# A change to a kernel

A Trainium2 kernel in Tile. Each change is traced through the code before it is run; then its result is given, and at the end why.

## The inputs

From the reference program:

~~~python
D_MODEL = 2048
BATCH = 1
SEQ = 256
DEPTH = 2
GRID_W = 64
A_HEAD_DIM = 128
A_WIDTH = D_MODEL // 2
A_HEADS = A_WIDTH // A_HEAD_DIM
HGRN_CHUNK = 64
B_WIDTH = D_MODEL // 2
B_GROUP_DIM = 128
B_GROUPS = B_WIDTH // B_GROUP_DIM
B_CHUNK = 128
IN0_COLS = 5 * A_WIDTH + 2 * B_WIDTH
MIX0_WIDTH = A_WIDTH + B_WIDTH
C_HEAD_DIM = 128
C_Q_HEADS = D_MODEL // C_HEAD_DIM
C_KV_HEADS = C_Q_HEADS // 4
C_GROUP = C_Q_HEADS // C_KV_HEADS
C_Q_BLOCK = 128
ROPE_THETA = 10000.0
IN1_COLS = (C_Q_HEADS + 2 * C_KV_HEADS) * C_HEAD_DIM
MIX1_WIDTH = C_Q_HEADS * C_HEAD_DIM
D_FF = 5632
CONV_W = 3
N_EVEN = (DEPTH + 1) // 2
N_ODD = DEPTH // 2
ALPHA = (2.0 * DEPTH) ** 0.25
BETA = (8.0 * DEPTH) ** -0.25
LN_EPS = 1e-5
RMS_EPS = 1e-6
kernel_name = 'hybrid_hgrn2_gmlp_axialgqa_convffn_deepnorm'
_drawn_inputs = setup_inputs
def setup_inputs(seed: int = 0) -> dict:
    key = jax.random.key(seed)
    ks = jax.random.split(key, 24)
    f32 = jnp.float32
    def nrm(k, shape, scale):
        return jax.random.normal(k, shape, f32) * scale
    return {
        'x': nrm(ks[0], (BATCH, SEQ, D_MODEL), 1.0),
        'w_in_ab': nrm(ks[1], (N_EVEN, D_MODEL, IN0_COLS), D_MODEL ** -0.5),
        'hgrn_lb_table': nrm(ks[2], (DEPTH + 1, A_WIDTH), 0.1),
        'hgrn_norm_g': 1.0 + nrm(ks[3], (N_EVEN, A_WIDTH), 0.02),
        'gmlp_ln_g': 1.0 + nrm(ks[4], (N_EVEN, B_WIDTH), 0.02),
        'gmlp_ln_b': nrm(ks[5], (N_EVEN, B_WIDTH), 0.02),
        'gmlp_ws': nrm(ks[6], (N_EVEN, B_GROUPS, B_CHUNK, B_CHUNK), B_CHUNK ** -0.5),
        'gmlp_bias': 1.0 + nrm(ks[7], (N_EVEN, B_GROUPS, B_CHUNK), 0.02),
        'w_out_ab': nrm(ks[8], (N_EVEN, MIX0_WIDTH, D_MODEL), BETA * MIX0_WIDTH ** -0.5),
        'w_in_attn': nrm(ks[9], (N_ODD, D_MODEL, IN1_COLS), D_MODEL ** -0.5),
        'q_norm_g': 1.0 + nrm(ks[10], (N_ODD, C_HEAD_DIM), 0.02),
        'k_norm_g': 1.0 + nrm(ks[11], (N_ODD, C_HEAD_DIM), 0.02),
        'w_out_attn': nrm(ks[12], (N_ODD, MIX1_WIDTH, D_MODEL), BETA * MIX1_WIDTH ** -0.5),
        'ffn_up': nrm(ks[13], (DEPTH, D_MODEL, 2 * D_FF), D_MODEL ** -0.5),
        'ffn_conv_w': nrm(ks[14], (DEPTH, CONV_W, 2 * D_FF), CONV_W ** -0.5),
        'ffn_conv_b': nrm(ks[15], (DEPTH, 2 * D_FF), 0.02),
        'ffn_down': nrm(ks[16], (DEPTH, D_FF, D_MODEL), BETA * D_FF ** -0.5),
        'ln1_g': 1.0 + nrm(ks[17], (DEPTH, D_MODEL), 0.02),
        'ln1_b': nrm(ks[18], (DEPTH, D_MODEL), 0.02),
        'ln2_g': 1.0 + nrm(ks[19], (DEPTH, D_MODEL), 0.02),
        'ln2_b': nrm(ks[20], (DEPTH, D_MODEL), 0.02),
    }
def setup_inputs(seed=0):
    import zlib
    import numpy as np
    out = dict(_drawn_inputs(seed))
    spreads = {}
    factors = {'hgrn_lb_table': 5.983,
     'hgrn_norm_g': 8.0,
     'gmlp_ln_g': 8.0,
     'gmlp_ln_b': 8.0,
     'gmlp_bias': 8.0,
     'q_norm_g': 8.0,
     'k_norm_g': 8.0,
     'ffn_conv_b': 6.744}
    for name, (base, spread) in spreads.items():
        noise = np.random.default_rng([zlib.crc32(name.encode()), seed]).standard_normal(out[name].shape)
        drawn = base * np.exp(spread * noise) if base else spread * noise
        out[name] = __import__('jax').numpy.asarray(drawn.astype(out[name].dtype))
    for name, factor in factors.items():
        out[name] = (out[name] * factor).astype(out[name].dtype)
    return out
~~~

## The kernel

This version passes the check below. Parts that the changes do not touch are left out, as marked.

~~~python
import math
from contextlib import ExitStack
import concourse.bass as bass
import concourse.tile as tile
from concourse import mybir
from concourse._compat import with_exitstack
F32 = mybir.dt.float32
F32R = mybir.dt.float32r
I32 = mybir.dt.int32
AF = mybir.ActivationFunctionType
ALU = mybir.AluOpType
AX = mybir.AxisListType
P = 128
T = 256
D = 2048
KT = D // P
DFF = 5632
NUP = DFF // 256
NH = 8
ALPHA = 4.0 ** 0.25
# ... lines 21 to 26 stand in the diff
def trunk_kernel(
    ctx: ExitStack,
    tc: tile.TileContext,
    x_tok: bass.AP,
    x_fm: bass.AP,
    w_in0: bass.AP,
    w_out0: bass.AP,
    w_in1: bass.AP,
    w_out1: bass.AP,
    w_up: bass.AP,
    w_down: bass.AP,
    conv: bass.AP,
    ln_rows: bass.AP,
    small: bass.AP,
    gm_rows: bass.AP,
    gm_bias: bass.AP,
    gm_ws: bass.AP,
    qk_rows: bass.AP,
    ident_d: bass.AP,
    masks_d: bass.AP,
    rope_d: bass.AP,
    out: bass.AP,
):
    nc = tc.nc
    PS = bass.MemoryType.PSUM
    cst = ctx.enter_context(tc.tile_pool(name="cst", bufs=1))
    wst = ctx.enter_context(tc.tile_pool(name="wst", bufs=4))
    whl = ctx.enter_context(tc.tile_pool(name="whl", bufs=4))
    tiny = ctx.enter_context(tc.tile_pool(name="tiny", bufs=2))
    psp = ctx.enter_context(tc.tile_pool(name="psp", bufs=8, space=PS))
    xh = cst.tile([P, KT, T], F32R, name="xh")
    xl = cst.tile([P, KT, T], F32R, name="xl")
    xt = cst.tile([P, 2, D], F32, name="xt")
    row_g = cst.tile([P, D], F32, name="row_g")
    row_b = cst.tile([P, D], F32, name="row_b")
    ident = cst.tile([P, P], F32, name="ident")
    stats = cst.tile([P, 2, 4, 6], F32, name="stats")
    ln_eps = cst.tile([P, 1], F32, name="ln_eps")
    rms_eps = cst.tile([P, 1], F32, name="rms_eps")
    cv = cst.tile([P, NUP, 2, 2, 4], F32, name="cv")
    def bank():
        return psp.tile([P, 512], F32, name="ps")
# ... lines 69 to 78 stand in the diff
    def mm3(o, ah, al, bh, bl, start, stop):
        nc.tensor.matmul(o, ah, bh, start=start, stop=False, skip_group_check=True)
        nc.tensor.matmul(o, ah, bl, start=False, stop=False, skip_group_check=True)
        nc.tensor.matmul(o, al, bh, start=False, stop=stop, skip_group_check=True)
# ... lines 83 to 94 stand in the diff
    def fm_block(w, act, nkb):
        ps = [bank(), bank()]
        for kb in range(nkb):
            h, l = wtile(w[kb])
            for j in range(2):
                k = 2 * kb + j
                ah, al = act(k)
                for c in range(4):
                    o = ps[c // 2][:, (c % 2) * T:(c % 2 + 1) * T]
# ... lines 104 to 135 stand in the diff
        shape = list(v.shape)
        t = tiny.tile(shape, F32, name="nt%d" % shape[-1])
        nc.scalar.activation(t, v, AF.Ln)
        nc.scalar.activation(r, t, AF.Exp, scale=-0.5)
        nc.vector.tensor_mul(t, r, r)
# ... lines 141 to 150 stand in the diff
        nb = tiny.tile([P, 1], F32, name="nb")
        nc.vector.bn_aggr(mv, stats[:, tt])
# ... lines 153 to 195 stand in the diff
            blocks = {}
            def evac(b, ps):
                c = ev.tile([P, 4, T], F32, name="c")
                for i in range(4):
                    h = ps[i // 2][:, (i % 2) * T:(i % 2 + 1) * T]
                    prm = cv[:, b, i // 2, i % 2]
                    nc.scalar.activation(c[:, i], h, AF.Identity, bias=prm[:, 3:4], scale=prm[:, 1:2])
                    nc.vector.scalar_tensor_tensor(c[:, i, 1:T], h[:, 0:T - 1], prm[:, 0:1], c[:, i, 1:T], ALU.mult, ALU.add)
                    nc.vector.scalar_tensor_tensor(c[:, i, 0:T - 1], h[:, 1:T], prm[:, 2:3], c[:, i, 0:T - 1], ALU.mult, ALU.add)
                nc.scalar.activation(c[:, 0:2], c[:, 0:2], AF.Silu)
                nc.gpsimd.tensor_mul(c[:, 0:2], c[:, 0:2], c[:, 2:4])
                ah = actp.tile([P, 2, T], F32R, name="ah")
                al = actp.tile([P, 2, T], F32R, name="al")
                split(ah, al, c[:, 0:2])
                blocks[b] = (ah, al)
# ... lines 211 to 229 stand in the diff
        mixp = st0.enter_context(tc.tile_pool(name="mixp", bufs=1))
        mh = mixp.tile([P, KT, T], F32R, name="mh")
        ml = mixp.tile([P, KT, T], F32R, name="ml")
        def m_act(k):
            return mh[:, k], ml[:, k]
        with ExitStack() as st1:
            gp = st1.enter_context(tc.tile_pool(name="gp", bufs=1))
            c0 = st1.enter_context(tc.tile_pool(name="c0", bufs=1))
            ones = c0.tile([P, P], F32, name="ones")
            msk = c0.tile([P, 2, P], I32, name="msk")
            sm0 = c0.tile([P, 2 * T], F32, name="sm0")
            sm1 = c0.tile([P, 2 * T], F32, name="sm1")
            cm = [sm0, sm1]
            sc0 = c0.tile([P, 2 * T], F32, name="sc0")
            sc1 = c0.tile([P, 2 * T], F32, name="sc1")
            sc = [sc0, sc1]
            smal = c0.tile([P, 32], F32, name="smal")
            lb = c0.tile([P, NH], F32, name="lb")
            oml = c0.tile([P, NH], F32, name="oml")
            gmw = c0.tile([P, NH, P], F32, name="gmw")
# ... lines 250 to 258 stand in the diff
                    nc.vector.memset(cm[d].rearrange("p (n c) -> p n c", c=64)[:, :, d * 63:d * 63 + 1], 0.0)
                    nc.vector.memset(sc[d], 0.0)
                tb = smal[:, 0:24].rearrange("p (j h) -> p j h", j=3)
                e3 = c0.tile([P, 3, NH], F32, name="e3")
                nc.vector.tensor_max(lb, tb[:, 0], tb[:, 1])
                nc.vector.tensor_max(lb, lb, tb[:, 2])
                for j in range(3):
                    nc.vector.tensor_sub(e3[:, j], tb[:, j], lb)
                nc.scalar.activation(e3, e3, AF.Exp)
                nc.vector.tensor_add(oml, e3[:, 0], e3[:, 1])
                nc.vector.tensor_add(oml, oml, e3[:, 2])
                nc.vector.reciprocal(oml, oml)
# ... lines 271 to 282 stand in the diff
                for tt in range(2):
                    nc.scalar.copy(t[:, tt], ps[tt])
                iv[c] = t
            def q_evac(p, ps):
                q = gp.tile([P, 512], F32, name="q", bufs=1)
                gs = gp.tile([P, 512], F32, name="gs", bufs=2)
                nc.scalar.copy(q, ps[0])
                nc.scalar.activation(gs, ps[1], AF.Sigmoid)
                for i in range(2):
                    cs = slice(i * T, i * T + T)
                    h = 2 * p + i
                    nc.vector.scalar_tensor_tensor(gs[:, cs], ps[1][:, cs], ng[:, h:h + 1], gs[:, cs], ALU.mult, ALU.mult)
                return q, gs
            def f_evac(p, ps, q):
                res = []
                for d in range(2):
# ... lines 299 to 304 stand in the diff
                    tcl = gp.tile([P, 512], F32, name="tcl", bufs=2)
                    td = gp.tile([P, 512], F32, name="td", bufs=2)
                    tk = gp.tile([P, 512], F32, name="tk", bufs=1)
                    dec = gp.tile([P, 8], F32, name="dec", bufs=4)
                    for i in range(2):
                        h = 2 * p + i
                        cs = slice(i * T, i * T + T)
                        nc.vector.tensor_scalar(ta[:, cs], ta[:, cs], oml[:, h:h + 1], lb[:, h:h + 1], ALU.mult, ALU.add)
                    nc.gpsimd.tensor_scalar(tk, ta, -1.0, 1.0, ALU.mult, ALU.add)
                    nc.scalar.activation(ta, ta, AF.Ln)
                    if d == 0:
                        nc.vector.tensor_tensor_scan(tb, cm[0], ta, 0.0, ALU.mult, ALU.add)
                    else:
                        def rev(a):
                            return bass.AP(a.tensor, a.offset + 511, [list(a.ap[0]), [-1, 512]])
                        nc.vector.tensor_tensor_scan(rev(tb[:, 0:512]), rev(cm[1][:, 0:512]), rev(ta[:, 0:512]), 0.0, ALU.mult, ALU.add)
# ... lines 321 to 323 left out
                    last = 63 if d == 0 else 0
                    b_mid = _ap(tb[:, mid:mid + 1], [64, 8], [0, 64])
                    b_last = _ap(tb[:, last:last + 1], [64, 8], [0, 64])
                    nc.vector.tensor_sub(v3(ta), v3(tb), b_mid)
                    nc.vector.tensor_sub(v3(tcl), v3(tb), b_last)
                    nc.scalar.activation(td, ta, AF.Exp)
                    nc.scalar.activation(ta, ta, AF.Exp, scale=-1.0)
                    nc.scalar.activation(tb, tb, AF.Exp)
                    nc.scalar.activation(tcl, tcl, AF.Exp, scale=-1.0)
                    nc.vector.tensor_copy(dec, v3(tb)[:, :, last])
                    nc.vector.tensor_mul(td, td, q)
                    nc.vector.tensor_mul(ta, ta, tk)
                    nc.gpsimd.tensor_mul(tcl, tcl, tk)
                    nc.gpsimd.tensor_mul(tb, tb, q)
                    res[d] = (td, ta, tb, tcl, dec)
                return res
# ... lines 340 to 345 stand in the diff
                    for i in range(2):
                        for tt in range(2):
                            cs = slice(i * T + tt * P, i * T + tt * P + P)
                            mm(ps[:, cs], ke[:, cs], qe[:, cs], start=(i == 0 and tt == 0), stop=True)
# ... lines 350 to 357 stand in the diff
                    for d in range(2):
                        for tt in range(2):
                            c = (2 * d + tt) * P
# ... lines 361 to 367 stand in the diff
                    for d, n in ((0, 0), (0, 2), (1, 2), (0, 1), (1, 3), (1, 1)):
                        r = slice((n % 2) * 64, (n % 2) * 64 + 64)
                        a = len([key for key in at if key[1] % 2 == n % 2])
                        o = pk[n % 2][:, a * P:a * P + P]
                        at[d, n] = o
                        mm(o, kd[r, 2 * d + n // 2], v[r, n // 2, hc[i]:hc[i] + P], start=(a == 0), stop=True)
                    for d in range(2):
                        order = (0, 1, 2) if d == 0 else (3, 2, 1)
                        nc.scalar.copy(S[:, d, 0], at[d, order[0]])
                        for a in (1, 2):
                            nn = i * 4 + order[a]
# ... lines 379 to 385 stand in the diff
                    for tt in range(2):
                        cs = slice(i * T + tt * P, i * T + tt * P + P)
                        for d in range(2):
                            mm(po[:, cs], v[:, tt, vs], sc[d][:, cs], start=(i == 0 and tt == 0 and d == 0), stop=False)
                    for d in range(2):
                        for a in range(3):
                            n = a + 1 if d == 0 else 2 - a
                            cs = slice(i * T + n * 64, i * T + n * 64 + 64)
                            mm(po[:, cs], states[i][:, d, a], res[d][2][:, cs], start=False, stop=(d == 1 and a == 2))
                yield
                sq = gp.tile([P, 512], F32, name="sq", bufs=1)
# ... lines 397 to 405 stand in the diff
                nc.vector.scalar_tensor_tensor(nw, pm, rms_eps, nw, ALU.add, ALU.mult)
                nc.vector.tensor_scalar(nw, nw, -0.5, 1.5, ALU.mult, ALU.add)
                nc.gpsimd.tensor_mul(r0, r0, gs)
                nc.vector.tensor_mul(sq, po, nw)
                nc.vector.tensor_mul(sq, sq, r0)
                split(mh[:, 2 * p:2 * p + 2], ml[:, 2 * p:2 * p + 2], sq.rearrange("p (h t) -> p h t", h=2))
            def v_evac(c, ps):
                v = row_b.rearrange("p (a c) -> p a c", a=2)
                for tt in range(2):
                    nc.scalar.copy(v[:, tt, c * 512:c * 512 + 512], ps[tt])
                    nc.vector.bn_stats(stats[:, tt, c], v[:, tt, c * 512:c * 512 + 512])
# ... lines 417 to 422 stand in the diff
                    rs = tiny.tile([P, 1], F32, name="rs")
                    nc.vector.bn_aggr(mv, stats[:, tt, 0:2])
                    nc.vector.tensor_scalar(ve, mv[:, 1:2], LN_EPS, None, ALU.add)
                    rstd_of(rs, ve)
                    for c in range(2):
                        cs = slice(c * 512, c * 512 + 512)
# ... lines 429 to 435 stand in the diff
                        g = 2 * a + i
                        for tt in range(2):
                            c = (2 * i + tt) * P
                            mm(ps[:, c:c + P], v[:, tt, g * P:g * P + P], gmw[:, g], start=(i == 0 and tt == 0), stop=True)
                    s = gp.tile([P, 512], F32, name="ta" if a < 2 else "tb", bufs=2)
                    nc.vector.tensor_add(s.rearrange("p (g a t) -> p g a t", g=2, a=2),
                                         ps.rearrange("p (g a t) -> p g a t", g=2, a=2),
                                         _ap(gmb[:, 2 * a, 0:1], [P, 2], [0, 2], [1, P]))
                    sts.append(s)
                    yield
            def u_evac(c, ps):
                for b in range(2):
                    s = sts[2 * c + b]
                    k = NH + 4 * c + 2 * b
                    nc.vector.tensor_mul(s, s, ps[b])
                    split(mh[:, k:k + 2], ml[:, k:k + 2], s.rearrange("p (h t) -> p h t", h=2))
            order = ["I0", "Q0", "F0", "Q1", "F1", "Q2", "I1", "F2", "Q3", "F3", "V0", "V1", "U0", "U1"]
# ... lines 453 to 464 stand in the diff
                    consts2()
                if kind == "I":
                    i_evac(i, ps)
                elif kind == "Q":
                    qg[i] = q_evac(i, ps)
                elif kind == "F":
                    side.append(hgrn(i, f_evac(i, ps, qg[i][0]), qg[i][1]))
                elif kind == "V":
                    v_evac(i, ps)
                    if i == 1:
                        side.append(gmlp())
                else:
# ... lines 477 to 484 stand in the diff
        ml1 = mixp.tile([P, KT, T], F32R, name="ml1")
        def m1_act(k):
            return mh1[:, k], ml1[:, k]
        with ExitStack() as st1:
            ap = st1.enter_context(tc.tile_pool(name="ap", bufs=1))
            rope = ap.tile([P, 2, 2, P], F32, name="rope")
            rq = ap.tile([P, 2, 2, P], F32, name="rq")
            rk = ap.tile([P, 2, 2, P], F32, name="rk")
            kh = ap.tile([P, 4, T], F32R, name="kh")
# ... lines 494 to 505 stand in the diff
                t2 = ap.tile([P, 4, P], F32, name="t2", bufs=1)
                ss = tiny.tile([P, 4], F32, name="ss")
                rs = tiny.tile([P, 4], F32, name="rs4")
                pv = ps.rearrange("p (h d) -> p h d", h=4)
                nc.scalar.copy(q, pv)
                nc.scalar.activation(t1, pv, AF.Square)
                nc.vector.tensor_reduce(ss, t1, AX.X, ALU.add)
                nc.vector.tensor_scalar(ss, ss, 1.0 / P, RMS_EPS, ALU.mult, ALU.add)
                rstd_of(rs, ss)
                nc.vector.tensor_mul(q, q, _ap(rs[:, 0:1], [1, 4], [0, P]))
                nc.vector.tensor_mul(t1, q, _ap(tab[:, tt, 0, 0:1], [0, 4], [1, P]))
                for a in range(2):
                    nc.gpsimd.tensor_mul(_ap(t2[:, 0, 32 * a:32 * a + 1], [P, 4], [64, 2], [1, 32]),
# ... lines 519 to 524 stand in the diff
                ts = slice(tt * P, tt * P + P)
                split(oh[:, :, ts], ol[:, :, ts], pt.rearrange("p (h t) -> p h t", h=4))
            def attention(c, ps):
# ... lines 528 to 538 stand in the diff
                        mm3(pp[:, tt * T:tt * T + T], qh[:, i, ts], ql[:, i, ts], kh[:, c], kl[:, c],
                            start=(tt == 0), stop=True)
                    mx = tiny.tile([P, 2], F32, name="mx")
                    sm = tiny.tile([P, 2], F32, name="sm")
                    nc.vector.tensor_reduce(mx, pp.rearrange("p (a s) -> p a s", a=2), AX.X, ALU.max)
                    nc.vector.tensor_scalar(mx, mx, -scale, None, ALU.mult)
                    pr = ap.tile([P, 2, T], F32, name="pr", bufs=2)
                    for tt in range(2):
                        nc.scalar.activation(pr[:, tt], pp[:, tt * T:tt * T + T], AF.Exp,
                                             bias=mx[:, tt:tt + 1], scale=scale, accum_out=sm[:, tt:tt + 1])
# ... lines 549 to 581 stand in the diff
    return np.ascontiguousarray(w.reshape(k // 256, 2, 128, n // 512, 512).transpose(3, 0, 2, 1, 4))
def _layout(np, i):
    g = {k: np.asarray(v) for k, v in i.items()}
    d = {}
    x = g["x"][0]
    d["x_tok"] = x.reshape(2, 128, 2048)
    d["x_fm"] = x.T.reshape(16, 128, 256).transpose(1, 0, 2)
# ... lines 589 to 591 left out
    for name in _ORDER0:
        kind, n = name[0], int(name[1])
        if kind in "IUV":
            o = off[kind.lower()] + 512 * n
            cols.append(w[:, o:o + 512])
        else:
            for part in ("q", "g") if kind == "Q" else ("fw", "bw"):
                o = off[part] + 256 * n
                cols.append(w[:, o:o + 256])
    d["w_in0"] = _blocks(np, np.concatenate(cols, axis=1))
    d["w_out0"] = _blocks(np, g["w_out_ab"][0])
    w = g["w_in_attn"][0]
    d["w_in1"] = _blocks(np, np.concatenate([w[:, 2048:2560], w[:, 2560:3072], w[:, :2048]], axis=1))
    d["w_out1"] = _blocks(np, g["w_out_attn"][0])
    d["w_up"] = np.stack([
        _blocks(np, u.reshape(2048, 2, 22, 256).transpose(0, 2, 1, 3).reshape(2048, 11264)) for u in g["ffn_up"]])
    d["w_down"] = np.stack([_blocks(np, u) for u in g["ffn_down"]])
    cw = np.concatenate([g["ffn_conv_w"], g["ffn_conv_b"][:, None]], axis=1)
    d["conv"] = cw.reshape(2, 4, 2, 22, 2, 128).transpose(0, 5, 3, 2, 4, 1)
    d["ln_rows"] = np.stack([g["ln1_g"], g["ln1_b"], g["ln2_g"], g["ln2_b"]], axis=1)
    d["small"] = np.concatenate([g["hgrn_lb_table"].reshape(24, 128), g["hgrn_norm_g"].reshape(8, 128)], axis=0).T
    d["gm_rows"] = np.concatenate([g["gmlp_ln_g"], g["gmlp_ln_b"]], axis=0)
    d["gm_bias"] = g["gmlp_bias"].reshape(1, 1024)
    d["gm_ws"] = g["gmlp_ws"][0].transpose(2, 0, 1)
# ... lines 616 to 618 left out
    d["qk_rows"] = np.concatenate([qg, swap(qg), kg, swap(kg)])[None]
    d["ident"] = np.eye(128, dtype=np.float32)
# ... lines 621 to 629 left out
    d["rope"] = np.stack([cos, sin], axis=1).reshape(2, 128, 2, 128).transpose(1, 0, 2, 3).astype(np.float32)
    return {k: np.ascontiguousarray(v) for k, v in d.items()}
_INS = ["x_tok", "x_fm", "w_in0", "w_out0", "w_in1", "w_out1", "w_up", "w_down", "conv", "ln_rows", "small",
        "gm_rows", "gm_bias", "gm_ws", "qk_rows", "ident", "masks", "rope"]
def _build(data):
    import concourse.bacc as _bacc
    nc = _bacc.Bacc("TRN2", target_bir_lowering=False, num_devices=1)
    arrays, args = {}, []
    for name in _INS:
        a = data[name]
# ... lines 640 to 646 stand in the diff
    import numpy as _np
    from concourse.bass_utils import run_bass_kernel_spmd as _run
    nc, arrays = _build(_layout(_np, inputs))
    r = _run(nc, [arrays], core_ids=[0])
    return r.results[0]["out_0_dram"].reshape(1, 256, 2048)
~~~

## The check

Each version is built for the chip and then run in the instruction-level simulator with its race detector on. The run must end, and the outputs must be finite and agree with the reference within bounds. A version can fail by a data race, a semaphore race, a deadlock, NaN or inf, wrong values, a read of memory that it has not written, or a refusal by the build. The simulator fills memory that was never written with NaN and refuses most reads of bytes that still belong to an earlier tile. Tile gives a tile its slot at its first write; tiles of one tag take their slots in the order in which the code first writes them, while other ready work may be reordered; a deadlock over slots is found when the kernel is built.

## Change 1, to the kernel above

~~~diff
--- before.py
+++ after.py
@@ -21,6 +21,7 @@
 LN_EPS = 1e-5
 RMS_EPS = 1e-6
 ACT_BUFS = 12
+HOLD = 4
 def _ap(ap, *dims):
     return bass.AP(ap.tensor, ap.offset, [list(ap.ap[0])] + [list(d) for d in dims])
 @with_exitstack
@@ -69,10 +70,10 @@
     def split(h, l, src):
         nc.scalar.copy(h, src)
         nc.vector.tensor_sub(l, src, h.bitcast(F32))
-    def wtile(src):
+    def wtile(src, pool=None):
         s = wst.tile([P, 2, 512], F32, name="s")
-        h = whl.tile([P, 2, 512], F32R, name="h")
-        l = whl.tile([P, 2, 512], F32R, name="l")
+        h = (pool or whl).tile([P, 2, 512], F32R, name="h")
+        l = (pool or whl).tile([P, 2, 512], F32R, name="l")
         nc.sync.dma_start(s, src)
         split(h, l, s)
         return h, l
@@ -83,12 +84,16 @@
     def mm(o, a, b, start, stop):
         nc.tensor.matmul(o, a, b, start=start, stop=stop, skip_group_check=True)
     side = []
+    nxt_id = [0]
     def tick():
         if side:
             try:
                 next(side[0])
             except StopIteration:
                 side.pop(0)
+    def wait(n):
+        for _ in range(n):
+            yield
     def flush():
         while side:
             tick()
@@ -104,32 +109,27 @@
                     cs = slice(c * P, c * P + P)
                     mm3(o, h[:, j, cs], l[:, j, cs], ah, al,
                         start=(k == 0 and c % 2 == 0), stop=(k == 2 * nkb - 1))
-            tick()
+                tick()
         return ps
-    def tm_block(w, act, kbs, hold=0, done=None):
-        ps = [bank(), bank()]
-        n = len(kbs)
-        def part(i, hl, tt):
+    class TmBlock:
+        def __init__(self, w, act, kbs):
+            self.w, self.act, self.kbs, self.ps = w, act, kbs, [bank(), bank()]
+        def part(self, i, hl, tt):
+            n, ts = len(self.kbs), slice(tt * P, tt * P + P)
             for j in range(2):
-                ah, al = act(2 * kbs[i] + j)
-                ts = slice(tt * P, tt * P + P)
-                mm3(ps[tt], ah[:, ts], al[:, ts], hl[0][:, j], hl[1][:, j],
+                ah, al = self.act(2 * self.kbs[i] + j)
+                mm3(self.ps[tt], ah[:, ts], al[:, ts], hl[0][:, j], hl[1][:, j],
                     start=(i == 0 and j == 0), stop=(i == n - 1 and j == 1))
-        for i in range(n - hold):
-            hl = wtile(w[kbs[i]])
-            part(i, hl, 0)
-            part(i, hl, 1)
-            tick()
-        if hold:
-            hls = [wtile(w[kbs[i]]) for i in range(n - hold, n)]
-            for tt in range(2):
-                for i, hl in zip(range(n - hold, n), hls):
-                    part(i, hl, tt)
-                done(ps[tt], tt)
-        elif done is not None:
-            done(ps[0], 0)
-            done(ps[1], 1)
-        return ps
+        def both(self, lo, hi):
+            for i in range(lo, hi):
+                hl = wtile(self.w[self.kbs[i]])
+                self.part(i, hl, 0)
+                tick()
+                self.part(i, hl, 1)
+                tick()
+            return self
+    def tm_block(w, act, kbs):
+        return TmBlock(w, act, kbs).both(0, len(kbs)).ps
     def x_act(k):
         return xh[:, k], xl[:, k]
     def rstd_of(r, v):
@@ -141,10 +141,12 @@
         nc.vector.tensor_mul(t, t, v)
         nc.vector.tensor_scalar(t, t, -0.5, 1.5, ALU.mult, ALU.add)
         nc.vector.tensor_mul(r, r, t)
+    def load(dst, src):
+        tc.keep_in_program_order(nc.sync.dma_start(dst, src))
     def load_rows(layer, which):
         for dst, i in ((row_g, 2 * which), (row_b, 2 * which + 1)):
-            nc.sync.dma_start(dst, ln_rows[layer, i].partition_broadcast(P))
-    def ln_half(tt, final):
+            load(dst, ln_rows[layer, i].partition_broadcast(P))
+    def ln_stat(tt):
         mv = tiny.tile([P, 2], F32, name="mv")
         ve = tiny.tile([P, 1], F32, name="ve")
         rs = tiny.tile([P, 1], F32, name="rs")
@@ -153,43 +155,90 @@
         nc.vector.tensor_scalar(ve, mv[:, 1:2], LN_EPS, None, ALU.add)
         rstd_of(rs, ve)
         nc.vector.scalar_tensor_tensor(nb, mv[:, 0:1], -1.0, rs, ALU.mult, ALU.mult)
-        for q in range(4):
-            cs = slice(q * 512, q * 512 + 512)
-            z = xt[:, tt, cs]
-            if q % 2 == 0:
-                nc.vector.scalar_tensor_tensor(z, z, mv[:, 0:1], row_g[:, cs], ALU.subtract, ALU.mult)
-                nc.vector.scalar_tensor_tensor(z, z, rs, row_b[:, cs], ALU.mult, ALU.add)
-            else:
-                nc.scalar.activation(z, z, AF.Identity, bias=nb, scale=rs)
-                nc.gpsimd.tensor_mul(z, z, row_g[:, cs])
-                nc.gpsimd.tensor_add(z, z, row_b[:, cs])
-            if final:
-                nc.sync.dma_start(out[tt, :, cs], z)
-                continue
-            pt = bank()
-            for i in range(4):
-                nc.tensor.transpose(pt[:, i * P:i * P + P], xt[:, tt, q * 512 + i * P:q * 512 + i * P + P], ident)
-            ts = slice(tt * P, tt * P + P)
-            pv = pt.rearrange("p (k t) -> p k t", k=4)
-            split(xh[:, 4 * q:4 * q + 4, ts], xl[:, 4 * q:4 * q + 4, ts], pv)
-    def resid(n, last, scaled=True, final=False):
-        def done(ps, tt):
-            z = xt[:, tt, n * 512:n * 512 + 512]
-            if scaled:
-                nc.vector.scalar_tensor_tensor(z, z, ALPHA, ps, ALU.mult, ALU.add)
-            else:
-                nc.vector.tensor_add(z, z, ps)
-            if last:
-                nc.vector.bn_stats(stats[:, tt, n], z)
-                if n == 3:
-                    ln_half(tt, final)
-        return done
-    def out_proj(w, act, korder, layer):
-        for n in range(4):
-            tm_block(w[n], act, korder, hold=4 if n == 3 else 0, done=resid(n, True))
-    def ffn(layer, final):
+        return mv, rs, nb
+    def ln_norm(tt, q, st, on_dve, final):
+        mv, rs, nb = st
+        cs = slice(q * 512, q * 512 + 512)
+        z = xt[:, tt, cs]
+        if on_dve:
+            nc.vector.scalar_tensor_tensor(z, z, mv[:, 0:1], row_g[:, cs], ALU.subtract, ALU.mult)
+            nc.vector.scalar_tensor_tensor(z, z, rs, row_b[:, cs], ALU.mult, ALU.add)
+        else:
+            nc.scalar.activation(z, z, AF.Identity, bias=nb, scale=rs)
+            nc.gpsimd.tensor_mul(z, z, row_g[:, cs])
+            nc.gpsimd.tensor_add(z, z, row_b[:, cs])
+        if final:
+            nc.sync.dma_start(out[tt, :, cs], z)
+    def ln_turn(tt, q):
+        pt = bank()
+        for i in range(4):
+            c = q * 512 + i * P
+            nc.tensor.transpose(pt[:, i * P:i * P + P], xt[:, tt, c:c + P], ident)
+        ts = slice(tt * P, tt * P + P)
+        split(xh[:, 4 * q:4 * q + 4, ts], xl[:, 4 * q:4 * q + 4, ts], pt.rearrange("p (k t) -> p k t", k=4))
+    def resid(ps, tt, n, last, scaled):
+        z = xt[:, tt, n * 512:n * 512 + 512]
+        if scaled:
+            nc.vector.scalar_tensor_tensor(z, z, ALPHA, ps, ALU.mult, ALU.add)
+        else:
+            nc.vector.tensor_add(z, z, ps)
+        if last:
+            nc.vector.bn_stats(stats[:, tt, n], z)
+    def ln_tables():
+        tc.keep_in_program_order(nc.scalar.preload_act_table_set("natural_log_exp_and_others"))
+    def boundary(w, act, kbs, n, scaled, nxt):
+        final = nxt is None
+        E = mybir.EngineType
+        with tc.tile_pool(name="hold%d" % nxt_id[0], bufs=HOLD) as hold:
+            nxt_id[0] += 1
+            blk = TmBlock(w, act, kbs)
+            m = len(kbs) - HOLD
+            blk.both(0, m)
+            ln_tables()
+            with tc.manual_schedule(engines={E.PE, E.DVE, E.Activation}):
+                hls = [wtile(w[kbs[m + i]], hold) for i in range(HOLD)]
+                for i in range(HOLD):
+                    blk.part(m + i, hls[i], 0)
+                if not final:
+                    nb = TmBlock(nxt, x_act, list(range(KT // 2)))
+                    nls = [wtile(nxt[i]) for i in range(HOLD)]
+                resid(blk.ps[0], 0, n, True, scaled)
+                st = ln_stat(0)
+                for q in (0, 1, 2, 3):
+                    ln_norm(0, q, st, q in (0, 3), final)
+                for i in range(HOLD):
+                    blk.part(m + i, hls[i], 1)
+                if not final:
+                    ln_turn(0, 0)
+                    ln_turn(0, 1)
+                resid(blk.ps[1], 1, n, True, scaled)
+                st = ln_stat(1)
+                for q in (0, 1, 2, 3):
+                    ln_norm(1, q, st, q in (0, 3), final)
+                if final:
+                    return None
+                for i in range(HOLD):
+                    nb.part(i, nls[i], 0)
+                ln_turn(1, 0)
+                ln_turn(1, 1)
+                for i in range(HOLD):
+                    nb.part(i, nls[i], 1)
+                for q in (2, 3):
+                    ln_turn(0, q)
+                    ln_turn(1, q)
+                for i in range(HOLD, KT // 2):
+                    hl = wtile(nxt[i], hold)
+                    nb.part(i, hl, 0)
+                    nb.part(i, hl, 1)
+            return nb.ps
+    def out_proj(w, act, nxt):
+        for n in range(3):
+            ps = tm_block(w[n], act, list(range(8)))
+            for tt in range(2):
+                resid(ps[tt], tt, n, True, True)
+        return boundary(w[3], act, list(range(8)), 3, True, nxt)
+    def ffn(layer, first, nxt):
         load_rows(layer, 1)
-        nc.sync.dma_start(cv, conv[layer])
         with ExitStack() as st:
             actp = st.enter_context(tc.tile_pool(name="actp%d" % layer, bufs=ACT_BUFS))
             ev = st.enter_context(tc.tile_pool(name="ev%d" % layer, bufs=2))
@@ -211,19 +260,39 @@
             def a_act(k):
                 ah, al = blocks[k // 2]
                 return ah[:, k % 2], al[:, k % 2]
+            def turn(ps):
+                us = []
+                for tt in range(2):
+                    u = ev.tile([P, 512], F32, name="u")
+                    nc.scalar.copy(u, ps[tt])
+                    us.append(u)
+                for _ in range(4):
+                    yield
+                pf = [bank(), bank()]
+                for c in range(4):
+                    for tt in range(2):
+                        o = (c % 2) * T + tt * P
+                        nc.tensor.transpose(pf[c // 2][:, o:o + P], us[tt][:, c * P:c * P + P], ident)
+                evac(0, pf)
             half = NUP // 2
             for ph in range(2):
                 for b in range(ph * half, ph * half + half):
-                    evac(b, fm_block(w_up[layer, b], x_act, KT // 2))
+                    if b == 0:
+                        side.append(turn(first))
+                    else:
+                        evac(b, fm_block(w_up[layer, b], x_act, KT // 2))
+                flush()
                 kbs = list(range(ph * half, ph * half + half))
                 for n in range(4):
-                    tm_block(w_down[layer, n], a_act, kbs, hold=4 if ph == 1 and n == 3 else 0,
-                             done=resid(n, ph == 1, scaled=(ph == 0), final=final))
-    for g in range(4):
-        s = wst.tile([P, 2, 512], F32, name="s")
-        sv = s.rearrange("p j c -> p (j c)").rearrange("p (k t) -> p k t", k=4)
-        nc.sync.dma_start(sv, x_fm[:, 4 * g:4 * g + 4])
-        split(xh[:, 4 * g:4 * g + 4], xl[:, 4 * g:4 * g + 4], sv)
+                    if ph == 1 and n == 3:
+                        return boundary(w_down[layer, n], a_act, kbs, n, False, nxt)
+                    ps = tm_block(w_down[layer, n], a_act, kbs)
+                    for tt in range(2):
+                        resid(ps[tt], tt, n, ph == 1, ph == 0)
+    def x_load(gp, kb):
+        s = gp.tile([P, 512], F32, name=("ta", "tb", "td")[kb % 3], bufs=2).rearrange("p (k t) -> p k t", k=2)
+        nc.sync.dma_start(s, x_fm[:, 2 * kb:2 * kb + 2])
+        split(xh[:, 2 * kb:2 * kb + 2], xl[:, 2 * kb:2 * kb + 2], s)
     nc.vector.memset(ln_eps, LN_EPS)
     nc.vector.memset(rms_eps, RMS_EPS)
     with ExitStack() as st0:
@@ -250,9 +319,9 @@
             gmb = c0.tile([P, NH, P], F32, name="gmb")
             ng = smal[:, 24:32]
             def consts():
-                nc.sync.dma_start(ident, ident_d)
-                nc.sync.dma_start(msk, masks_d)
-                nc.sync.dma_start(smal, small)
+                load(ident, ident_d)
+                load(msk, masks_d)
+                load(smal, small)
                 nc.vector.memset(ones, 1.0 / P)
                 for d in range(2):
                     nc.vector.memset(cm[d], 1.0)
@@ -271,12 +340,12 @@
                 nc.vector.tensor_mul(lb, e3[:, 0], oml)
                 nc.vector.tensor_scalar(oml, lb, -1.0, 1.0, ALU.mult, ALU.add)
             def consts2():
-                nc.sync.dma_start(gmw, gm_ws)
-                nc.sync.dma_start(gmb.rearrange("p g t -> p (g t)"), gm_bias[0].partition_broadcast(P))
-                nc.sync.dma_start(row_g[:, 0:1024], gm_rows[0].partition_broadcast(P))
-                nc.sync.dma_start(row_g[:, 1024:2048], gm_rows[1].partition_broadcast(P))
+                load(gmw, gm_ws)
+                load(gmb.rearrange("p g t -> p (g t)"), gm_bias[0].partition_broadcast(P))
+                load(row_g[:, 0:1024], gm_rows[0].partition_broadcast(P))
+                load(row_g[:, 1024:2048], gm_rows[1].partition_broadcast(P))
                 for tt in range(2):
-                    nc.sync.dma_start(xt[:, tt], x_tok[tt])
+                    load(xt[:, tt], x_tok[tt])
             iv = {}
             def i_evac(c, ps):
                 t = gp.tile([P, 2, 512], F32, name="iv", bufs=1)
@@ -299,6 +368,7 @@
                     ta = gp.tile([P, 512], F32, name="ta", bufs=2)
                     nc.scalar.activation(ta, ps[d], AF.Sigmoid)
                     res.append([ta])
+                ln_tables()
                 for d in range(2):
                     ta = res[d][0]
                     tb = gp.tile([P, 512], F32, name="tb", bufs=2)
@@ -340,6 +410,7 @@
             def hgrn(p, res, gs):
                 v = iv[p // 2]
                 hc = [(2 * p + i) % 4 * P for i in range(2)]
+                yield from wait(5)
                 for d in range(2):
                     qe, ke = res[d][0], res[d][1]
                     ps = bank()
@@ -350,8 +421,7 @@
                     mb = _ap(msk[:, d, 0:1], [0, 4], [1, P])
                     nc.vector.copy_predicated(sc[d].rearrange("p (a t) -> p a t", a=4), mb,
                                               ps.rearrange("p (a t) -> p a t", a=4))
-                    yield
-                po = None
+                    yield from wait(2)
                 states = []
                 for i in range(2):
                     pt = bank()
@@ -361,7 +431,7 @@
                             nc.tensor.transpose(pt[:, c:c + P], res[d][3][:, i * T + tt * P:i * T + tt * P + P], ident)
                     kd = gp.tile([P, 4, P], F32, name="kd", bufs=1)
                     nc.scalar.copy(kd.rearrange("p a t -> p (a t)"), pt)
-                    yield
+                    yield from wait(3)
                     S = gp.tile([P, 2, 3, P], F32, name="S", bufs=2)
                     pk = [bank(), bank()]
                     at = {}
@@ -379,7 +449,7 @@
                             nc.vector.scalar_tensor_tensor(S[:, d, a], S[:, d, a - 1], res[d][4][:, nn:nn + 1],
                                                            at[d, order[a]], ALU.mult, ALU.add)
                     states.append(S)
-                    yield
+                    yield from wait(3)
                 po = bank()
                 for i in range(2):
                     vs = slice(hc[i], hc[i] + P)
@@ -397,9 +467,11 @@
                 r0 = gp.tile([P, 512], F32, name="r0", bufs=1)
                 nw = gp.tile([P, 512], F32, name="nw", bufs=1)
                 nc.scalar.activation(sq, po, AF.Square)
+                yield from wait(3)
                 pm = bank()
                 mm(pm, ones, sq, start=True, stop=True)
                 yield
+                ln_tables()
                 nc.scalar.activation(nw, pm, AF.Ln, bias=rms_eps)
                 nc.scalar.activation(r0, nw, AF.Exp, scale=-0.5)
                 nc.vector.tensor_mul(nw, r0, r0)
@@ -417,6 +489,7 @@
             sts = []
             def gmlp():
                 v = row_b.rearrange("p (a c) -> p a c", a=2)
+                ln_tables()
                 for tt in range(2):
                     mv = tiny.tile([P, 2], F32, name="mv")
                     ve = tiny.tile([P, 1], F32, name="ve")
@@ -429,7 +502,7 @@
                         cb = slice(1024 + c * 512, 1024 + c * 512 + 512)
                         nc.vector.scalar_tensor_tensor(v[:, tt, cs], v[:, tt, cs], mv[:, 0:1], row_g[:, cs], ALU.subtract, ALU.mult)
                         nc.vector.scalar_tensor_tensor(v[:, tt, cs], v[:, tt, cs], rs, row_g[:, cb], ALU.mult, ALU.add)
-                yield
+                yield from wait(5)
                 for a in range(4):
                     ps = bank()
                     for i in range(2):
@@ -453,12 +526,18 @@
             qg = {}
             for n, name in enumerate(order):
                 kind, i = name[0], int(name[1])
-                if kind in "IV":
+                if n == 0:
+                    blk = TmBlock(w_in0[0], x_act, list(range(8)))
+                    for kb in range(8):
+                        x_load(gp, kb)
+                        blk.both(kb, kb + 1)
+                    ps = blk.ps
+                elif kind in "IV":
                     ps = tm_block(w_in0[n], x_act, list(range(8)))
                 else:
+                    ps = fm_block(w_in0[n], x_act, 8)
                     if name == "U0":
                         flush()
-                    ps = fm_block(w_in0[n], x_act, 8)
                 if n == 0:
                     consts()
                 if n == 1:
@@ -477,8 +556,9 @@
                     u_evac(i, ps)
             flush()
         load_rows(0, 0)
-        out_proj(w_out0, m_act, list(range(8)), 0)
-    ffn(0, False)
+        load(cv, conv[0])
+        up0 = out_proj(w_out0, m_act, w_up[0, 0])
+    in1 = ffn(0, up0, w_in1[0])
     with ExitStack() as st0:
         mixp = st0.enter_context(tc.tile_pool(name="mixq", bufs=1))
         mh1 = mixp.tile([P, KT, T], F32R, name="mh1")
@@ -494,12 +574,14 @@
             kl = ap.tile([P, 4, T], F32R, name="kl")
             vh = ap.tile([P, 2, 512], F32R, name="vh")
             vl = ap.tile([P, 2, 512], F32R, name="vl")
-            nc.sync.dma_start(rope, rope_d)
-            nc.sync.dma_start(row_g[:, 0:512], qk_rows[0].partition_broadcast(P))
+            load(rope, rope_d)
+            load(row_g[:, 0:512], qk_rows[0].partition_broadcast(P))
             for dst, o in ((rq, 0), (rk, 256)):
                 for c in range(2):
                     nc.vector.tensor_mul(dst[:, :, c], rope[:, :, c], _ap(row_g[:, o + c * P:o + c * P + 1], [0, 2], [1, P]))
             load_rows(1, 0)
+            load(cv, conv[1])
+            ln_tables()
             def norm_rope(ps, tt, tab, oh, ol):
                 q = ap.tile([P, 4, P], F32, name="qs", bufs=2)
                 t1 = ap.tile([P, 4, P], F32, name="t1", bufs=2)
@@ -519,6 +601,7 @@
                                          _ap(q[:, 0, 32 - 32 * a:33 - 32 * a], [P, 4], [64, 2], [1, 32]),
                                          _ap(tab[:, tt, 1, 32 * a:32 * a + 1], [0, 4], [64, 2], [1, 32]))
                 nc.vector.tensor_add(t1, t1, t2)
+                yield from wait(3)
                 pt = bank()
                 for i in range(4):
                     nc.tensor.transpose(pt[:, i * P:i * P + P], t1[:, i], ident)
@@ -528,11 +611,12 @@
                 qh = ap.tile([P, 4, T], F32R, name="qh", bufs=1)
                 ql = ap.tile([P, 4, T], F32R, name="ql", bufs=1)
                 for tt in range(2):
-                    norm_rope(ps[tt], tt, rq, qh, ql)
-                yield
+                    yield from norm_rope(ps[tt], tt, rq, qh, ql)
+                yield from wait(2)
                 scale = P ** -0.5
-                for i in range(4):
-                    hd = 4 * c + i
+                prs, ths = {}, {}
+                cs = slice(c * P, c * P + P)
+                def scores(i):
                     pp = bank()
                     for tt in range(2):
                         ts = slice(tt * P, tt * P + P)
@@ -549,33 +633,57 @@
                     nc.vector.reciprocal(sm, sm)
                     for tt in range(2):
                         nc.vector.tensor_scalar(pr[:, tt], pr[:, tt], sm[:, tt:tt + 1], None, ALU.mult)
-                    yield
+                    prs[i] = pr
+                def turn(i):
                     pt = bank()
                     for s in range(2):
                         for tt in range(2):
                             o = s * T + tt * P
-                            nc.tensor.transpose(pt[:, o:o + P], pr[:, tt, s * P:s * P + P], ident)
+                            nc.tensor.transpose(pt[:, o:o + P], prs[i][:, tt, s * P:s * P + P], ident)
                     th = ap.tile([P, 2, T], F32R, name="th", bufs=2)
                     tl = ap.tile([P, 2, T], F32R, name="tl", bufs=2)
                     split(th, tl, pt.rearrange("p (s t) -> p s t", s=2))
+                    ths[i] = th, tl
+                def values(i):
                     po = bank()
+                    th, tl = ths[i]
                     for s in range(2):
-                        cs = slice(c * P, c * P + P)
                         mm3(po[:, 0:T], vh[:, s, cs], vl[:, s, cs], th[:, s], tl[:, s], start=(s == 0), stop=(s == 1))
-                    split(mh1[:, hd], ml1[:, hd], po[:, 0:T])
-                    yield
-            ps = tm_block(w_in1[0], x_act, list(range(8)))
-            for tt in range(2):
-                norm_rope(ps[tt], tt, rk, kh, kl)
+                    split(mh1[:, 4 * c + i], ml1[:, 4 * c + i], po[:, 0:T])
+                for a in range(6):
+                    if a >= 2:
+                        values(a - 2)
+                        yield
+                    if 1 <= a < 5:
+                        turn(a - 1)
+                        yield
+                    if a < 4:
+                        scores(a)
+                        yield
+            def k_side(ps):
+                for tt in range(2):
+                    yield from norm_rope(ps[tt], tt, rk, kh, kl)
+            side.append(k_side(in1))
             ps = tm_block(w_in1[1], x_act, list(range(8)))
             for tt in range(2):
                 split(vh[:, tt], vl[:, tt], ps[tt])
             for c in range(4):
                 ps = tm_block(w_in1[2 + c], x_act, list(range(8)))
                 side.append(attention(c, ps))
+            b0 = TmBlock(w_out1[0], m1_act, list(range(8)))
+            b1 = TmBlock(w_out1[1], m1_act, list(range(8)))
+            b0.both(0, 6)
+            b1.both(0, 6)
             flush()
-        out_proj(w_out1, m1_act, list(range(8)), 1)
-    ffn(1, True)
+            for n, blk in ((0, b0), (1, b1)):
+                blk.both(6, 8)
+                for tt in range(2):
+                    resid(blk.ps[tt], tt, n, True, True)
+        ps = tm_block(w_out1[2], m1_act, list(range(8)))
+        for tt in range(2):
+            resid(ps[tt], tt, 2, True, True)
+        up1 = boundary(w_out1[3], m1_act, list(range(8)), 3, True, w_up[1, 0])
+    ffn(1, up1, None)
 _ORDER0 = ["I0", "Q0", "F0", "Q1", "F1", "Q2", "I1", "F2", "Q3", "F3", "V0", "V1", "U0", "U1"]
 def _blocks(np, w):
     k, n = w.shape
@@ -640,7 +748,7 @@
         arrays[f"in_{name}_dram"] = a
         args.append(nc.dram_tensor(f"in_{name}_dram", a.shape, mybir.dt.from_np(a.dtype), kind="ExternalInput").ap())
     args.append(nc.dram_tensor("out_0_dram", (2, 128, 2048), F32, kind="ExternalOutput").ap())
-    with tile.TileContext(nc) as tc:
+    with tile.TileContext(nc, schedule_with_timeline_sim=True) as tc:
         trunk_kernel(tc, *args)
     return nc, arrays
 def kernel(**inputs):
~~~

### Trace

**1. Hunks in order.**
- `HOLD = 4`. `wtile` takes an optional pool (tags `h`, `l`).
- `nxt_id` and `wait(n)` (n yields) are added. `fm_block` now ticks once per `j`.
- `TmBlock` replaces `tm_block`; `both` ticks twice per k-block.
- `load` pins DMA order.
- `ln_half` becomes `ln_stat`, `ln_norm`, `ln_turn`. `boundary` gets a `hold%d` pool and a manual schedule on three engines.
- `out_proj` and `ffn` hand the next block's banks on. `turn(first)` goes into `side`, with new tag `u` in `ev`.
- `x_load` uses tags `ta`, `tb`, `td` of `gp`.
- `hgrn` and `gmlp` get longer waits; `flush` at U0 moves after the block.
- `cv` loads move out of `ffn`.
- `norm_rope` becomes a generator; `attention` is a staged loop over `a`; `k_side` is added.
- `b0` and `b1` run k-blocks 0 to 5 of `w_out1` before `flush()`, reading `mh1` and `ml1`.
- `schedule_with_timeline_sim=True` is set.

**2. Is there space for the hold pool in `ffn`?** In bytes per partition:
- `cst`: xh, xl, xt and the two rows make 4 × 16384 = 65536. ident is 512, stats 192, the two epsilons padded 64, cv 22·2·2·4·4 = 1408. Total 67712.
- `wst` 16384 and `whl` 32768 bring 116864. `tiny`, about ten small tags by two slots, adds about 640: 117504.
- `actp`: 12 × 2 × 2048 = 49152, giving 166656. `ev`: c 2 × 4096 and u 2 × 2048 = 12288, giving 178944.
- hold: 4 × 2 × 4096 = 32768, giving 211712.

The Trainium skill's SBUF page leaves about 208 KiB, which is 212992. The sum fits with about 1.3 KB spare.

**3. Slots inside `boundary`.** The four `hls` pairs fill `hold`'s four slots; the four `nls` pairs fill `whl`'s four, whose earlier readers are the preceding `blk.part` matmuls. `wtile(nxt[i], hold)` for i = 4..7 reuses a slot after `blk.part(m + i, hls[i], 1)`, traced earlier. The banks are blk's two, nb's two and short-lived `pt`, at most eight. No cycle appears. For operand order, `nb.part(i, nls[i], 0)` with i = 0..3 reads xh k = 0..7 of token half 0, written by `ln_turn(0, 0)` and `ln_turn(0, 1)`. The second half follows `ln_turn(1, 0)` and `ln_turn(1, 1)`. k = 8..15 follow the loop over q in (2, 3). These reads are covered.

**4. Do `hgrn` ticks keep up with tag reuse?** Its yields are 5, 2×2, 2×(3+3), 1, 3 and 1: 26, so 27 ticks including the pop. From F0 to the `f_evac` of F1 lie Q1 and F1 at 16 ticks each, 32. That is enough for `ta`, `tb` with two slots. F1 to I1's `i_evac` is Q2 and I1, again 32, so `iv` (one slot) is free of p = 1. F2 to F3 is 32. `gmlp` has 9 yields; the 16 ticks of U0's block finish it before `u_evac` reads `sts`. This holds.

**5. `turn(first)` in `ffn`.** It copies the banks, waits four, transposes and calls `evac(0, pf)`: five ticks of block 1's 16. `flush()` precedes `a_act`, so `blocks[0]` exists. `cv` is loaded by `load(cv, conv[0])` before `out_proj`, and by `load(cv, conv[1])` after the first `ffn`. Nothing is unwritten here.

**6. Does `b0.both(0, 6)` read only written heads?** `m1_act(k)` returns `mh1[:, k]`. k-block 4 reads k = 8, 9 and k-block 5 reads k = 10, 11, which only `split(mh1[:, 4 * c + i], ...)` for c = 2 writes. Whether that has been traced by then depends on ticks.

Attention's yields: two `norm_rope` calls of 3 give 6, `wait(2)` makes 8. Then:
- a=0: scores(0), 9
- a=1: turn(0) 10, scores(1) 11
- a=2: values(0) 12, turn(1) 13, scores(2) 14
- a=3: values(1) 15, turn(2) 16, scores(3) 17
- a=4: values(2) 18, turn(3) 19
- a=5: values(3) 20

The pop is tick 21, since `tick` spends a call on `StopIteration`.

**7. Queue position on entering b0.** `k_side` needs 7 ticks and ends within `w_in1[1]`'s 16. The c=0 block ticks an empty list; attention(0) is then appended. The c=1 block gives it ticks 1..16. The c=2 block gives ticks 17..21, five, leaving 11 for attention(1). The c=3 block gives attention(1) its last ten (12..21), leaving 6 for attention(2). Attention(3) is appended behind it.

So b0 starts with heads 0..7 written and attention(2) at yield 6. No other call ticks in between: `split` and `append` do not.

**8. Run `b0.both(0, 6)`.** Each trip is wtile, part 0, tick, part 1, tick.
- i=0: reads k = 0, 1, written. Attention(2) reaches 8.
- i=3: reads k = 6, 7, written. It reaches 14 after this trip.
- i=4, part 0: k = 8 was written at yield 12. k = 9 needs values(1), yield 15, not yet run. The matmul takes `mh1[:, 9]` and `ml1[:, 9]`, columns 0..127, unwritten. The following tick runs values(1), so part 1 is covered.
- i=5: after trip 4 the count is 16. Part 0 reads k = 10, 11, needing yields 18 and 20; both are unwritten. Part 1, at 17, reads both unwritten too.

**9. Could something else write those bytes or reorder them?** `mh1` and `ml1` are new tiles of `mixq`, whose printed lines show no memset. Tile's dependencies come from code order, so a later write waits on the earlier read, not the reverse. The space was `ffn` 0's pools before, so the bytes are an earlier tile's or never written. `b1` is safe: 18 on entry, it reaches 21 by its third tick, before its i=4. The finding stands for b0 only, on every schedule.

**10. Other places.** The `blk.both(6, 8)` reads come after `flush()`, so k = 12..15 are written. PSUM: b0 and b1 hold four banks and attention(3)'s input two more, leaving two to rotate for attention(2); its `pp`, `pt` and `po` are each emptied soon after being written. The Trainium skill does not say anything about the builder's treatment of `keep_in_program_order` and `preload_act_table_set`; they stay an unknown.

**11. Weighing.** The certain fault is the read of heads 9, 10 and 11 of `mh1` and `ml1` before attention(2) writes them. Space fits narrowly and no slot cycle was found. A refused read of unwritten or earlier-tile bytes is expected before NaN or wrong values could be reported.

Verdict before the run: it reads memory that it has not written, or goes out of bounds (chance of passing: 4 in 100).

### Result

The version read memory that it had not written, or went out of bounds.

~~~text
RuntimeError: Attempt to read data for sbuf tensor mh1_12116 (id: 1472) accessed memory that's potentially conflicting with
  - ah_10772 (line 256, id: 1277)
~~~

## Trying a fix

Step 8 found this: `b0` reads heads 9, 10 and 11 early. The message's `mh1_12116` is that tile, and `ah_10772` (line 256) is the earlier `actp` tile in those bytes. A repair must trace k-blocks 4 and 5 of `b0` after attention(2) ends.

~~~diff
--- before.py
+++ after.py
@@ -673,6 +673,7 @@
             b0 = TmBlock(w_out1[0], m1_act, list(range(8)))
             b1 = TmBlock(w_out1[1], m1_act, list(range(8)))
-            b0.both(0, 6)
+            b0.both(0, 4)
             b1.both(0, 6)
+            b0.both(4, 6)
             flush()
             for n, blk in ((0, b0), (1, b1)):
~~~

`b0.both(0, 4)` reads heads 0 to 7 and takes attention(2) from 6 to 14. The seventh tick of `b1` retires it at 21, before `b1` reads head 8; `b0.both(4, 6)` follows. The 24 ticks before `flush()`, the banks and the tiles stay the same. Each block keeps its accumulation order. The remaining risk is a second fault in layer 1's boundary or last feed-forward part, which the early stop may have hidden. Chance of passing: 85 in 100.

The patched version passed the check.

The run confirms that the new order removes the refused read; the patched version was not run on a chip. It cures the fault: every head that `b0` and `b1` read is now written earlier in code order. All twelve k-blocks still precede `flush()`; only the unbroken run of `b0` is given up. "must trace k-blocks 4 and 5 of `b0` after attention(2) ends" is too strong: ticks 15 and 20 suffice.

## Why change 1 failed

Tile's dependencies come from code order, so a read traced before its write gets no wait on it; the check's statement adds the refusal of bytes that still belong to an earlier tile. Before the change, `flush()` ran every attention generator to its end before `out_proj(w_out1, ...)` traced a read. A chip would be harmed (not run): the read comes first in code order, so the projection multiplies stale bytes.

The trace in hindsight. The trace's forecast was right, and steps 6 to 8 decided it. Step 9 left open "an earlier tile's or never written"; the message settles it as an earlier tile. The build also finished, so the narrow space sum of step 2 and the slot order of step 3 did not stop it. Step 10 left `keep_in_program_order` and `preload_act_table_set` open; they built, and the patched version passed with both in place. Its pass also shows that no second fault that the check catches lay behind the refused read.

To carry over. When a consumer block is moved ahead of a `flush()` of side generators, count the ticks up to each read and compare them with the yield at which that slice is written, for each token half.
